# A change to a kernel

A Trainium2 kernel in raw Bass. Each change is traced through the code before it is run; then its result is given, and at the end why.

## The inputs

From the reference program:

~~~python
D_MODEL = 1024
BATCH = 1
SEQ = 256
DEPTH = 2
N_MIXERS = 2
HEAD_DIM = 64
FOX_HEADS = D_MODEL // HEAD_DIM
DIL_HEADS = D_MODEL // HEAD_DIM
DIL_CONFIGS = ((128, 1), (512, 4), (2048, 16))
N_DIL_GROUPS = len(DIL_CONFIGS)
ROPE_THETA = 500000.0
ROPE_DIM = HEAD_DIM // 4
D_FF = 2816
Q_BLOCK = 128
EPS = 1e-6
MACARON_WEIGHT = 0.5
N_SUBLAYERS = 3
N_FOX_LAYERS = (DEPTH + 1) // 2
N_DIL_LAYERS = DEPTH // 2
FOX_IN = 3 * FOX_HEADS * HEAD_DIM + FOX_HEADS
DIL_IN = N_DIL_GROUPS * 3 * DIL_HEADS * HEAD_DIM
D_MIX = D_MODEL
C_CONV = D_MIX // 4
NSA_HEADS = 4
C_NSA = NSA_HEADS * HEAD_DIM
C_SGU = D_MIX // 4
C_POOL = D_MIX // 4
CONV_K = 31
CMP_LEN = 32
CMP_STRIDE = 16
SEL_LEN = 64
SEL_TOPK = 16
WINDOW = 512
SGU_CHUNK = 128
SGU_GROUPS = 4
POOL_WINDOWS = (2, 4, 8, 16)
FFN_DIM = 2816
FFN_CONV_K = 3
ROPE_THETA_2 = 10000.0
RMS_EPS = 1e-6
LN_EPS = 1e-5
NEG_INF = -1e30
FORCE_SCORE = 1e6
N_IN = 2 * C_CONV + C_NSA + 6 * HEAD_DIM + 3 * NSA_HEADS + 2 * C_SGU + C_POOL
def setup_inputs(seed=0):
    out = dict(first_inputs(seed))
    for name, value in second_inputs(seed + 1).items():
        if name != "x":
            out[name + "_2"] = value
    return out
def setup_inputs(seed=0):
    import zlib
    import numpy as np
    out = dict(_drawn_inputs(seed))
    spreads = {}
    factors = {'mod_b': 3.858,
     'norm_g': 5.755,
     'fox_q_g': 8.0,
     'fox_k_g': 8.0,
     'dil_q_g': 8.0,
     'dil_k_g': 8.0,
     'conv_dw_b_2': 90.253,
     'conv_ln_b_2': 200.0,
     'nsa_pe_k_2': 64.0,
     'nsa_pe_v_2': 20.953,
     'sgu_ln_g_2': 24.744,
     'sgu_ln_b_2': 64.0,
     'norm_mix_pre_2': 5.233,
     'norm_mix_post_2': 6.956,
     'norm_ffn_pre_2': 4.793,
     'norm_ffn_post_2': 6.844,
     'conv_ln_g_2': 64.0,
     'nsa_ck_w1_2': 8.0,
     'nsa_ck_w2_2': 8.0,
     'nsa_cv_w1_2': 3.291,
     'sgu_b_2': 8.0,
     'pool_scale_2': 8.0,
     'ffn_conv_b_2': 8.0}
    for name, (base, spread) in spreads.items():
        noise = np.random.default_rng([zlib.crc32(name.encode()), seed]).standard_normal(out[name].shape)
        drawn = base * np.exp(spread * noise) if base else spread * noise
        out[name] = __import__('jax').numpy.asarray(drawn.astype(out[name].dtype))
    for name, factor in factors.items():
        out[name] = (out[name] * factor).astype(out[name].dtype)
    return out
~~~

## The kernel

This version passes the check below. Parts that the changes do not touch are left out, as marked.

~~~python
from contextlib import ExitStack
import numpy as np
import concourse.bass as bass
from concourse import mybir
F32 = mybir.dt.float32
F32R = mybir.dt.float32r
I32 = mybir.dt.int32
ALU = mybir.AluOpType
ACT = mybir.ActivationFunctionType
AX = mybir.AxisListType
P = 128
T = 256
NT = T // P
D = 1024
KC = D // P
LAYERS = 2
HEADS, HD = 16, 64
PAIRS = HEADS // 2
# ... lines 19 to 28 left out
GROUPS = 3
# ... lines 30 to 38 left out
EPS, LN_EPS = 1e-6, 1e-5
# ... lines 40 to 49 left out
PHASES = [("ffn0", UPQ + DOWNQ), ("fox", 4 * 6), ("fox_out", 8), ("ffn1", UPQ + DOWNQ),
          ("ffn2", UPQ + DOWNQ), ("dil", 4 * 6 * GROUPS), ("dil_out", 8), ("ffn3", UPQ + DOWNQ),
# ... lines 52 to 66 left out
FOX_END = {(what, i): 4 * j + 3 for j, (what, i) in enumerate(FOX_STEPS)}
FOX_QK = {6: 0, 10: 1, 18: 2, 25: 3}
FOX_S = {10: 0, 12: 1, 14: 2, 16: 3, 20: 4, 22: 5, 26: 6, 27: 7}
FOX_T = {11: 0, 13: 1, 15: 2, 17: 3, 21: 4, 23: 5, 27: 6, 28: 7}
FOX_V = {12: 0, 14: 1, 16: 2, 18: 3, 22: 4, 24: 5, 28: 6, 29: 7}
FOX_O = {23: (0, 0, 2, 4), 24: (1, 2, 4, 5), 26: (2, 4, 6, 6), 29: (3, 6, 7, 6), 30: (4, 7, 8, 7)}
# ... lines 73 to 78 stand in the diff
                  ("pool_s", LAYERS * 2), ("fc_w", LAYERS * 3 * 44), ("fc_b", LAYERS * 44), ("sgu_b", LAYERS * 4),
                  ("c", KC)]:
    COLS[_name] = NCOLS
    NCOLS += _n
ROWS, NROWS = {}, 0
for _name, _n in [("fox_q", HD), ("fox_k", HD), ("dil_q", GROUPS * HD), ("dil_k", GROUPS * HD), ("b_f", HEADS), ("inv_freq", ROPE_HALF)]:
    ROWS[_name] = NROWS
    NROWS += _n
KONST, NKONST = {}, 0
for _name, _n in [("ident", P), ("ones", P), ("ntri", T), ("eps", 1), ("ln_eps", 1), ("causal", T + P), ("dil", GROUPS * P)]:
# ... lines 89 to 99 left out
        self.eng, self.sem, self.n, self.it, self.per, self.start = eng, sem, 0, None, 0, 0
# ... lines 101 to 107 left out
        self.it, self.per, self.start = it, per, self.n
# ... lines 109 to 111 left out
def build(nc, a, out):
    ctx = ExitStack()
    with ctx:
# ... lines 115 to 120 left out
        sizes = [("ring", SLOTS * HALF), ("w_hi", SPLITS * QUARTER), ("hT", KC * T), ("h_hi", KC * T), ("arena", ARENA),
                 ("wf", WF), ("wf_hi", WF)]
        slab_at, slab_n = {}, 0
        for n_, w_ in sizes:
            slab_at[n_] = slab_n
# ... lines 126 to 128 left out
        def over(name, at, shape, dt=F32):
            return nc.alloc_sbuf_tensor_at(name, shape, dt, offset=slab_base + 4 * at)
        ring = over("ring", slab_at["ring"], [P, SLOTS, HALF])
        ring_lo = over("ring_lo", slab_at["ring"], [P, SLOTS, HALF], F32R)
        w_hi = over("w_hi", slab_at["w_hi"], [P, SPLITS, QUARTER], F32R)
        hT = over("hT", slab_at["hT"], [P, KC, T])
        h_lo = over("h_lo", slab_at["hT"], [P, KC, T], F32R)
        h_hi = over("h_hi", slab_at["h_hi"], [P, KC, T], F32R)
        arena = over("arena", slab_at["arena"], [P, ARENA])
        hid_hi = over("hid_hi", slab_at["arena"], [P, FC * T], F32R)
        hid_lo = over("hid_lo", slab_at["arena"] + FC * T, [P, FC * T], F32R)
        hid_whole = over("hid_whole", slab_at["arena"] + FC * T, [P, FC * T])
        wf = over("wf", slab_at["wf"], [P, KC, HEADS])
        wf_lo = over("wf_lo", slab_at["wf"], [P, KC, HEADS], F32R)
        wf_hi = over("wf_hi", slab_at["wf_hi"], [P, KC, HEADS], F32R)
        x = sb("x", [P, NT, D])
        xn = sb("xn", [P, NT, D])
        gate = sb("gate", [P, 3, D])
# ... lines 147 to 162 left out
        ps = ctx.enter_context(nc.psum_tensor("ps", [P, 8, 512], F32))
        psf = ps[:, :, :].rearrange("p b n -> p (b n)")
        ident = konst[:, KONST["ident"]:KONST["ident"] + P]
        ones = konst[:, KONST["ones"]:KONST["ones"] + P]
        ntri = konst[:, KONST["ntri"]:KONST["ntri"] + T]
# ... lines 168 to 173 left out
        fox_s = [arena[:, 6144 + i * FW:6144 + (i + 1) * FW] for i in range(2)]
        fox_p = [arena[:, 6144 + (2 + i) * FW:6144 + (3 + i) * FW] for i in range(2)]
        sel = arena[0:HEADS, 7680:7680 + HEADS * P]
        sel_r = over("sel_r", slab_at["arena"] + 7680, [HEADS, HEADS * P], F32R)[:, :]
# ... lines 178 to 183 stand in the diff
        assert FIRST == len(mod_first)
        a0 = 5632
        cq = arena[:, a0:a0 + 1024].rearrange("p (t n) -> p t n", t=NT)
        rot = arena[:, a0 + 1024:a0 + 1792].rearrange("p (t n) -> p t n", t=NT)
# ... lines 188 to 239 left out
        sq_ready, ss_ready, rs_ready, qk_read, qn_ready, qk_T, qk_copied, v_copied = [sem(n) for n in ("sq_ready", "ss_ready", "rs_ready", "qk_read", "qn_ready", "qk_T", "qk_copied", "v_copied")]
        s_done, max_ready, exp_ready, p_T, pT_dve, pT_act, o_sum, o_ready = [
            sem(n) for n in ("s_done", "max_ready", "exp_ready", "p_T", "pT_dve", "pT_act", "o_sum", "o_ready")]
# ... lines 243 to 255 left out
        def val(it, c, per=RING):
# ... lines 257 to 260 left out
        def _(sp):
            for q in range(FIRST):
                at = 0
                for part in mod_first[q]:
                    w = min(part.shape[1], STEP - at)
                    sp.dma_start(part[:, 0:w], a["mod"][q, :, at:at + w]).then_inc(first_in[q], 16)
# ... lines 267 to 284 left out
        def _(pool):
# ... lines 286 to 332 left out
            pool.dma_start(sel, a["sel"]).then_inc(late_in, 16)
# ... lines 334 to 339 left out
            pool.dma_start(gate[:, 0, 0:GROUPS * T], a["dil_mask"]).then_inc(late_in, 16)
# ... lines 341 to 355 left out
        def _(pe):
# ... lines 357 to 363 left out
            def quarter(q, it, per, lhs, out_of, first, last, ends=False):
# ... lines 365 to 367 left out
                for n, (i, tt) in enumerate(order):
                    hi = w_hi[:, buf, i * 512:(i + 1) * 512]
                    lo = ring_lo[:, slot, half + i * 512:half + (i + 1) * 512]
# ... lines 371 to 389 left out
            def up_turned(q, bank, it, per, fresh):
                for r in range(4):
# ... lines 392 to 395 left out
                    for i in range(2):
                        for b in range(4):
                            o = i * 512 + b * P
                            hi, lo = w_hi[:, buf, o:o + P], ring_lo[:, slot, half + o:half + o + P]
# ... lines 400 to 409 left out
            def down_last(q, count, parts, bank):
                for kk in (count - 2, count - 1):
                    low_part(q + kk, None, 0)
                for tt in range(NT):
                    for kk in (count - 2, count - 1):
                        slot, half, buf = ((q + kk) // 2) % SLOTS, ((q + kk) % 2) * QUARTER, (q + kk) % SPLITS
                        x_hi, x_lo = parts(kk, tt)
                        for i in range(2):
                            hi = w_hi[:, buf, i * 512:(i + 1) * 512]
                            lo = ring_lo[:, slot, half + i * 512:half + (i + 1) * 512]
# ... lines 420 to 446 left out
            def mod_cols(layer, subs, bank=0):
# ... lines 448 to 450 left out
                for s in subs:
                    for kind in range(2):
                        for c in range(KC):
# ... lines 454 to 456 left out
                            at = (s * 2 + kind) * KC + c
# ... lines 458 to 511 left out
            def fox():
# ... lines 513 to 526 left out
                def running_sums():
# ... lines 528 to 530 left out
                    nc.tensor.matmul(ps[0:HEADS, 5, P:T], lf[:, HEADS:2 * HEADS], ntri[:, 0:P], start=False, stop=True).then_inc(cum_sum, 1)
                def turn_qk(z):
# ... lines 533 to 535 left out
                    if z == 2:
                        pe.wait_ge(max_ready, 8)
# ... lines 538 to 545 left out
                def scores(p, turned):
                    pe.wait_ge(qk_copied, turned)
                    if p > 0:
                        pe.wait_ge(max_ready, 2 * p)
# ... lines 550 to 564 left out
                def turn_probs(p):
                    if p == 0:
                        pe.wait_ge(qk_copied, 2)
                    elif p < 7:
                        pe.wait_ge(o_ready, 2 * p)
                    if p == 6:
                        pe.wait_ge(oT_lo, 3)
                    for e in range(2):
                        pe.wait_ge(exp_ready, 2 * p + e + 1)
                        for b in range(3):
                            mm = nc.tensor.transpose(ps[:, PT_BANK[p] + e, b * P:(b + 1) * P], fox_p[e][:, b * P:(b + 1) * P], ident)
                        mm.then_inc(p_T, 1)
                def turn_out(i, c0, c1, bank):
                    pe.wait_ge(o_ready, 2 * c1)
                    pe.wait_ge(max_ready, 12)
                    for c in range(c0, c1):
                        for tt in range(NT):
                            o = (c - c0) * T + tt * P
                            mm = nc.tensor.transpose(ps[:, bank, o:o + P], xn[:, tt, c * P:(c + 1) * P], ident)
                    mm.then_inc(o_T, 1)
                def values(p):
                    for e in range(2):
                        h = 2 * p + e
                        pe.wait_ge(pT_dve, 2 * p + 2)
                        def v(tile):
                            return fox_v[:, tile * D + h * HD:tile * D + (h + 1) * HD]
                        for i in range(2):
                            nc.tensor.matmul(ps[:, PT_BANK[p] + e, FW + HD:FW + 2 * HD], fox_pT[e][:, i * P:(i + 1) * P], v(i), start=(i == 0), stop=(i == 1))
                        nc.tensor.matmul(ps[:, PT_BANK[p] + e, FW:FW + HD], fox_pT[e][:, 2 * P:3 * P], v(0), start=True, stop=True).then_inc(o_sum, 1)
# ... lines 594 to 619 left out
                for kk in range(KC):
                    i = [n for n, o in enumerate(FOX_O.values()) if o[1] <= kk < o[2]][0]
                    pe.wait_ge(oT_lo, i + 1)
                    down(BASE["fox_out"], kk, KC, h_parts, 0)
                    after(24 + kk)
# ... lines 625 to 640 stand in the diff
                    mm.then_inc(s_done, 1)
# ... lines 642 to 666 stand in the diff
                    if h < HEADS:
                        scores(h)
                    if 1 <= h <= HEADS:
                        turn_probs(h - 1)
                    if h >= 2:
                        values(h - 2)
            def attention_out(name, a_0, k):
                pe.wait_ge(o_ready, a_0 + HEADS)
                for b in range(4):
                    for cc in range(2):
                        for tt in range(NT):
                            c = 2 * b + cc
                            mm = nc.tensor.transpose(ps[:, b, cc * T + tt * P:cc * T + (tt + 1) * P], xn[:, tt, c * P:(c + 1) * P], ident)
# ... lines 680 to 686 left out
            def mixer(l):
# ... lines 688 to 697 left out
                def turn_gated():
                    pe.wait_ge(a_gated, l + 1)
                    for c in range(2):
                        for tt in range(NT):
                            o = c * T + tt * P
                            mm = nc.tensor.transpose(ps[:, 6, o:o + P], ac[:, tt, c * P:(c + 1) * P], ident)
                    mm.then_inc(a_T, 1)
                def turn_qk(group, bank):
                    for n in range(4):
                        b = 4 * group + n
                        for tt in range(NT):
# ... lines 709 to 712 left out
                            else:
                                at = 4 + b - 6 if b < 8 else b - 8
                                src = rot[:, tt, at * HD:(at + 1) * HD]
                            o = (n % 2) * T + tt * P
                            mm = nc.tensor.transpose(ps[0:HD, bank + n // 2, o:o + P], src, ident)
# ... lines 718 to 899 left out
        def _(act):
            tick = Tick(act, act_tick)
            def split(first, end, it=None, per=0):
                for q in range(first, min(end, QUARTERS)):
# ... lines 904 to 908 left out
                    nc.scalar.activation(w_hi[:, q % SPLITS, :], ring[:, half % SLOTS, (q % 2) * QUARTER:(q % 2 + 1) * QUARTER],
                                         ACT.Copy).then_inc(w_hi_ready, 1)
# ... lines 911 to 930 left out
            def norm_parts(m):
                if m < 6:
                    act.wait_ge(col_ready, min(m + 1, 5))
                for b in range(4):
                    act.wait_ge(norm_T, 4 * m + b + 1)
                    for c in (2 * b, 2 * b + 1):
                        src = ps[:, 4 + b, (c % 2) * T:(c % 2 + 1) * T]
                        if m < 6:
                            ins = nc.scalar.activation(h_hi[:, c, :], src, ACT.Identity, bias=modcol[:, m % 3, 0, c:c + 1],
                                                       scale=modcol[:, m % 3, 1, c:c + 1])
# ... lines 941 to 958 left out
            def keep_hi(f, j, it):
                act.wait_ge(h_ready, val(it, UPS * f + j + 1))
                o, half = val(it, j * 512, RING * 512), (j % 2) * 512
                nc.scalar.activation(hid_hi[:, bass.ds(o, 512)], wb[:, half:half + 512], ACT.Copy).then_inc(hid_hi_ready, 1)
# ... lines 963 to 998 left out
            def qkv(q0, z0, w0, bufs, groups):
                def group(it):
                    def at(c, per):
                        return c if it is None else it * per + c
                    def copy_qk(z, j):
                        act.wait_ge(qk_T, at(z + 1, 4))
                        buf = bufs["qT"] if j < 2 else bufs["kT"]
                        o = at((j % 2) * 1024, PAIRS * T)
                        nc.scalar.activation(buf[:, bass.ds(o, 1024)], psf[:, 6 * 512:8 * 512], ACT.Copy).then_inc(qk_copied, 1)
                    for j in range(6):
                        split_step(q0 + 4 * j, it, 24)
                        act.wait_ge(quarter_done, at(q0 + 4 * j + 4, 24))
                        b = UP_BANKS[j % 2]
                        if j < 4:
                            act.wait_ge(qk_read, at(z0 + j, 4))
                            nc.scalar.activation(wa[:, :], psf[:, b * 512:(b + 2) * 512], ACT.Square, scale=HD ** -0.5).then_inc(sq_ready, 1)
                            act.wait_ge(ss_ready, at(z0 + j + 1, 4))
# ... lines 1016 to 1025 left out
            def fox():
                def squares(z):
# ... lines 1028 to 1030 left out
                    nc.scalar.activation(wb[:, :], psf[:, b * 512:(b + 2) * 512], ACT.Copy).then_inc(qk_read, 1)
                    act.wait_ge(qk_read, z + 1)
                    nc.scalar.activation(wa[:, :], wb[:, :], ACT.Square, scale=HD ** -0.5).then_inc(sq_ready, 1)
# ... lines 1034 to 1036 left out
                def keep_v(i):
                    b = UP_BANKS[FOX_STEPS.index(("v", i)) % 2]
                    act.wait_ge(quarter_done, BASE["fox"] + FOX_END["v", i] + 1)
                    for tt in range(NT):
                        o = tt * D + i * 512
                        ins = nc.scalar.activation(fox_v[:, o:o + 512], ps[:, b + tt, :], ACT.Copy)
                    ins.then_inc(v_copied, 1)
                def keep_qk(z):
# ... lines 1045 to 1047 left out
                    nc.scalar.activation(fox_qT[:, o], ps[:, b, :], ACT.Copy, scale=HD ** -0.5)
                    nc.scalar.activation(fox_kT[:, o], ps[:, b + 1, :], ACT.Copy).then_inc(qk_copied, 1)
                def exps(p):
                    for e in range(2):
                        h = 2 * p + e
                        act.wait_ge(max_ready, h + 1)
                        if h >= 2:
                            act.wait_ge(p_T, h - 1)
                        for i, (lo, hi) in enumerate(((0, T), (T, FW))):
                            ins = nc.scalar.activation(fox_p[e][:, lo:hi], fox_s[e][:, lo:hi], ACT.Exp, scale=-1.0,
                                                       bias=nmax[:, e, i:i + 1], accum_out=lsum[:, h % 4, i:i + 1])
                        ins.then_inc(exp_ready, 1)
                def keep_out(i, c0, c1, bank):
                    act.wait_ge(o_T, i + 1)
                    nc.scalar.activation(h_hi[:, c0:c1, :].rearrange("p c t -> p (c t)"), ps[:, bank, 0:(c1 - c0) * T], ACT.Copy).then_inc(oT_hi, 1)
                for n in range(33):
# ... lines 1064 to 1066 left out
                    if n == 3:
                        act.wait_ge(f_abs, 1)
                        tick.mark(nc.scalar.activation(flog[:, 2, :], flog[:, 1, :], ACT.Exp, scale=-1.0))
                        tick.settle()
                        nc.scalar.activation(flog[:, 3, :], flog[:, 2, :], ACT.Ln, bias=1.0).then_inc(f_ln, 1)
                    if n == 8:
                        act.wait_ge(late_in, 16)
                        nc.scalar.activation(sel_r, sel, ACT.Copy).then_inc(sel_ready, 1)
# ... lines 1075 to 1083 left out
                    for what, i in done:
                        if what == "qk":
                            roots(i)
            def attention(G, a_0, bufs):
# ... lines 1088 to 1094 stand in the diff
                        if h >= 2:
                            act.wait_ge(p_T, a_0 + h - 1)
                        for i, (lo, hi) in enumerate(((0, S1), (S1, SW))):
                            ins = nc.scalar.activation(prob[h % 2][:, lo:hi], s[:, lo:hi], ACT.Exp, scale=-1.0,
                                                       bias=nmax[:, h % 2, i:i + 1], accum_out=lsum[:, h % 4, i:i + 1])
# ... lines 1100 to 1109 stand in the diff
                    nc.scalar.activation(h_hi[:, 2 * b:2 * b + 2, :].rearrange("p c t -> p (c t)"), ps[:, b, :], ACT.Copy).then_inc(oT_hi, 1)
                split(BASE[name] + 4, BASE[name] + 8 + LEAD - 1)
            def mixer(l):
                q0 = BASE[f"mix{l}"]
# ... lines 1114 to 1116 left out
                def exps(h):
# ... lines 1118 to 1121 left out
                    for k, (lo, hi) in enumerate(segs):
                        ins = nc.scalar.activation(nsaP[h % 2][:, lo:hi], nsaS[h % 2][:, lo:hi], ACT.Exp, scale=-1.0,
                                                   bias=nmax[:, h % 2, k:k + 1], accum_out=lsum[:, h % 4, k:k + 1])
                    ins.then_inc(nexp_ready, 1)
                def weighed(h):
# ... lines 1127 to 1129 left out
                    for k, (lo, hi) in enumerate(segs):
                        pr = nsaP[h % 2][:, lo:hi]
                        ins = nc.scalar.activation(pr, pr, ACT.Copy, scale=rsum[:, h % 2, k:k + 1])
# ... lines 1133 to 1138 left out
                nc.scalar.activation(cv[:, :, TAPS - 1:CVW], ps[:, 6, :].rearrange("p (c t) -> p c t", c=2), ACT.Copy).then_inc(cv_ready, 1)
                split(q0 + 9, q0 + 11)
                act.wait_ge(quarter_done, q0 + 8)
                nc.scalar.activation(cq[:, :, 0:C2], ps[:, bC:bC + 2, 0:C2], ACT.Copy, scale=HD ** -0.5)
                nc.scalar.activation(cq[:, :, C2:512], ps[:, bC:bC + 2, C2:512], ACT.Copy).then_inc(c_copied, 1)
                split(q0 + 11, q0 + 12)
                for g, (n, b) in enumerate(((0, bA), (2, bC), (1, 6))):
                    act.wait_ge(q_T, 3 * l + g + 1)
                    nc.scalar.activation(qkT[:, n * 1024:(n + 1) * 1024], psf[0:HD, b * 512:(b + 2) * 512], ACT.Copy).then_inc(qkT_ready, 1)
# ... lines 1148 to 1152 left out
                nc.scalar.activation(dv[:, :, :], ps[:, bD:bD + 2, 0:384], ACT.Copy).then_inc(d_copied, 1)
# ... lines 1154 to 1159 left out
                nc.scalar.activation(pT, ps[:, 7, :], ACT.Copy).then_inc(pool_copied, 1)
# ... lines 1161 to 1182 left out
                nc.scalar.activation(h_hi[:, 4:6, :].rearrange("p c t -> p (c t)"), ps[:, 6, :], ACT.Copy).then_inc(sgu_hi, 1)
# ... lines 1184 to 1187 left out
                nc.scalar.activation(h_hi[:, 2:4, :].rearrange("p c t -> p (c t)"), ps[:, 7, :], ACT.Copy).then_inc(no_hi, 1)
# ... lines 1189 to 1196 left out
                nc.scalar.activation(h_hi[:, 0:2, :], hT[:, 0:2, :], ACT.Copy).then_inc(conv_hi, 1)
# ... lines 1198 to 1221 left out
            nc.scalar.activation(wf_hi[:, :, :], wf[:, :, :], ACT.Copy).then_inc(wf_hi_ready, 1)
# ... lines 1223 to 1254 left out
        def _(dve):
# ... lines 1256 to 1291 left out
            def mod_begin(first, end):
                for q in range(first, end):
                    dve.wait_ge(first_in[q], 16 * len(mod_first[q]))
                    dst = accs[:, q * 512:(q + 1) * 512]
                    for k in range(KC):
                        at, part = k * 512, mod_first[q][0]
                        if at >= part.shape[1]:
                            at, part = at - part.shape[1], mod_first[q][1]
# ... lines 1300 to 1348 left out
            def update(u, end, s, weight, bank):
                w = (wa, wb)
                for tt, lo, hi in ((0, 0, D), (1, 0, 512), (1, 512, D)):
# ... lines 1352 to 1361 left out
                    v.tensor_tensor(x[:, tt, lo:hi], x[:, tt, lo:hi], w[tt][:, lo:hi], ALU.add).then_inc(x_half if hi == 512 else x_ready, 1)
            def update_normed(k, s, bank):
                w = (wa, wb)
                for tt in range(NT):
# ... lines 1366 to 1368 left out
                    for lo, hi in ((0, D),) if tt == 0 else ((0, 512), (512, D)):
# ... lines 1370 to 1373 left out
                        v.tensor_tensor(x[:, tt, lo:hi], x[:, tt, lo:hi], w[tt][:, lo:hi], ALU.add).then_inc(x_half if hi == 512 else x_ready, 1)
# ... lines 1375 to 1526 left out
            def qk(q0, z0, groups):
                def group(it):
                    def at(c, per):
                        return c if it is None else it * per + c
                    for j in range(4):
                        z, b = z0 + j, UP_BANKS[j % 2]
                        split_step(q0 + 4 * j, it, 24)
                        heads = psf[:, b * 512:(b + 2) * 512].rearrange("p (h d) -> p h d", d=HD)
                        qn = wb[:, :].rearrange("p (h d) -> p h d", d=HD)
                        dve.wait_ge(sq_ready, at(z + 1, 4))
                        v.tensor_reduce(ss16[:, :], wa[:, :].rearrange("p (h d) -> p h d", d=HD), AX.X, ALU.add).then_inc(ss_ready, 1)
                        dve.wait_ge(rs_ready, at(z + 1, 4))
                        tick.mark(v.reciprocal(rs16[:, :], rs16[:, :]))
                        tick.settle()
                        dve.wait_ge(qk_T, at(z, 4))
                        v.tensor_tensor(qn, heads, rs16[:, :].unsqueeze(2).broadcast_to([P, 16, HD]), ALU.mult).then_inc(qk_read, 1)
                        dve.wait_ge(qk_read, at(z + 1, 4))
# ... lines 1544 to 1564 left out
            def fox():
# ... lines 1566 to 1568 left out
                def normed(z):
                    heads = wb[:, :].rearrange("p (h d) -> p h d", d=HD)
# ... lines 1571 to 1581 left out
                def maxes(p):
                    causal = KONST["causal"]
                    for e in range(2):
# ... lines 1585 to 1588 left out
                        for i, (lo, hi) in enumerate(((0, T), (T, FW))):
                            ins = v.tensor_tensor_reduce(out=fox_s[e][:, lo:hi], in0=ps[:, 4 + e, lo:hi], in1=konst[:, causal + lo:causal + hi], scale=-1.0,
                                                         scalar=3.0e38, op0=ALU.add, op1=ALU.min, accum_out=nmax[:, e, i:i + 1])
                        ins.then_inc(max_ready, 1)
                def keep_pT(p):
                    for e in range(2):
                        h = 2 * p + e
                        dve.wait_ge(p_T, h + 1)
                        if h >= 2:
                            dve.wait_ge(o_sum, h - 1)
                        v.tensor_copy(fox_pT[e], ps[:, PT_BANK[p] + e, 0:FW]).then_inc(pT_dve, 1)
                def keep_out(i, c0, c1, bank):
                    dve.wait_ge(oT_hi, i + 1)
                    v.tensor_tensor(h_lo[:, c0:c1, :].rearrange("p c t -> p (c t)"), ps[:, bank, 0:(c1 - c0) * T],
                                    h_hi[:, c0:c1, :].rearrange("p c t -> p (c t)"), ALU.subtract).then_inc(oT_lo, 1)
                def out_heads(p):
                    for e in range(2):
                        h = 2 * p + e
                        dve.wait_ge(o_sum, h + 1)
# ... lines 1608 to 1610 left out
                        v.tensor_scalar(xn[:, 0, h * HD:(h + 1) * HD], ps[:, PT_BANK[p] + e, FW:FW + HD], rsum[:, e, 1:2], None, ALU.mult).then_inc(o_ready, 1)
# ... lines 1612 to 1637 left out
                        normed(z)
                        gained(z)
                    if n in FOX_MOD:
                        mod_nth(next(units))
# ... lines 1642 to 1653 stand in the diff
                    if h < HEADS:
# ... lines 1655 to 1674 stand in the diff
                for b in range(4):
                    dve.wait_ge(oT_hi, OT_FOX + b + 1)
                    two = slice(2 * b, 2 * b + 2)
                    v.tensor_tensor(h_lo[:, two, :].rearrange("p c t -> p (c t)"), ps[:, b, :],
                                    h_hi[:, two, :].rearrange("p c t -> p (c t)"), ALU.subtract).then_inc(oT_lo, 1)
                split(BASE[name] + 4, BASE[name] + 8 + LEAD - 1)
            def mixer(l):
# ... lines 1682 to 1685 left out
                tri = ntri[:, 0:P].unsqueeze(1).broadcast_to([P, 4, P])
# ... lines 1687 to 1691 left out
                def maxes(h):
# ... lines 1693 to 1696 left out
                    for k, (lo, hi, b, o) in enumerate(segs):
                        m = KONST2["nsa1"] + lo if lo < NS1 else KONST2["nsa0"] + lo - NS1
                        ins = v.tensor_tensor_reduce(out=nsaS[h % 2][:, lo:hi], in0=ps[:, (bC, bD)[h % 2] + b, o:o + hi - lo], in1=k2[:, m:m + hi - lo], scale=-1.0,
# ... lines 1700 to 1707 left out
                def take_probs(h):
# ... lines 1709 to 1712 left out
                    v.tensor_copy(nsaT[:, 0:768], psf[:, bA * 512:bA * 512 + 768])
# ... lines 1714 to 1813 left out
                v.tensor_tensor(flat(h_lo, 0), flat(hT, 0), flat(h_hi, 0), ALU.subtract).then_inc(conv_out, 1)
# ... lines 1815 to 1832 left out
            far = KONST["dil"]
# ... lines 1834 to 1845 left out
            qk(BASE["dil"], 4, GROUPS)
            split(BASE["dil_out"] + LEAD, BASE["dil_out"] + 4)
            dve.wait_ge(late_in, 32)
            attention(GROUPS, HEADS, dil_bufs, [gate[:, 0, 0:GROUPS * T], konst[:, far:far + GROUPS * P]])
# ... lines 1850 to 1864 left out
def _steps(w):
    n = w.shape[1] // 512
    return w.reshape(KC, P, n, 512).transpose(2, 1, 0, 3).reshape(n, P, STEP)
def _halves(steps):
    return steps.reshape(-1, P, 2, HALF).transpose(0, 2, 1, 3).reshape(-1, P, HALF)
def _down(w):
    n = w.shape[0] // (2 * P)
    return w.reshape(n, 2, P, D).transpose(0, 2, 1, 3).reshape(n, P, HALF)
def _gate_up(g, u):
    return _halves(_steps(np.stack([g.reshape(D, UPS, C2), u.reshape(D, UPS, C2)], axis=2).reshape(D, 2 * FF)))
def _fox_columns(w):
    at = {"q": 0, "k": HEADS * HD, "v": 2 * HEADS * HD}
    parts = []
    for what, i in FOX_STEPS:
        if what == "qk":
            parts += [w[:, at[c] + i * 256:at[c] + (i + 1) * 256] for c in "qk"]
# ... lines 1881 to 1886 stand in the diff
    t = np.arange(T)
    q, k = t[:, None], t[None, :]
    def tiles(seen):
        far = np.where(seen, np.float32(0), np.float32(-FAR)).astype(np.float32)
        return far[P:, :], far[:P, :P]
    causal = k <= q
    c1, c0 = tiles(causal)
    dil = [tiles(causal & ((q - k) % d == 0) & (q - k <= w)) for w, d in ((128, 1), (512, 4), (2048, 16))]
    eye = np.eye(P, dtype=np.float32)
    one = np.ones((P, P), np.float32)
    ntri = np.concatenate([-np.triu(one), -one], axis=1)
    first = [eye, one, ntri, one[:, :1] * np.float32(EPS), one[:, :1] * np.float32(LN_EPS), c1, c0] + [d[1] for d in dil]
    pool = []
    for w in POOLS:
        cnt = np.minimum(t + 1, w).astype(np.float32)[:, None]
        m = (np.where(causal & (q - k < w), np.float32(1), np.float32(0)) / cnt - np.eye(T, dtype=np.float32)).T.astype(np.float32)
        pool += [m[:P, :], m[P:, P:]]
    ends = np.arange(NCMP) * CMP_STRIDE + CMP_LEN - 1
    cmp_far = np.where(ends[None, :] <= q, np.float32(0), np.float32(-FAR)).astype(np.float32)
    inv = (np.float32(10000.0) ** (-np.arange(32, dtype=np.float32) * np.float32(2.0) / np.float32(HD))).astype(np.float32)
    ang = (t.astype(np.float32)[:, None] * inv[None, :]).astype(np.float32)
    def by_tile(v):
        return v.reshape(NT, P, -1).transpose(1, 0, 2).reshape(P, -1)
    late = (np.arange(P) >= CMP_LEN - 1).astype(np.float32)[:, None]
    second = pool + [c1, c1, c0, c0, cmp_far[:P], cmp_far[P:], by_tile(np.cos(ang)), by_tile(np.sin(ang)),
                     np.full((P, P), 1.0 / C2, np.float32), late]
    sel = np.repeat(np.eye(HEADS, dtype=np.float32), P, axis=1)
    cat = lambda parts: np.ascontiguousarray(np.concatenate(parts, axis=1), np.float32)
    return cat(first), cat(second), cat([d[0] for d in dil]), sel
def kernel(x, c, positions, mod_w, mod_b, norm_g, ffn_w_gate, ffn_w_up, ffn_w_down, fox_w_in, fox_b_f,
           fox_q_g, fox_k_g, fox_w_out, dil_w_in, dil_q_g, dil_k_g, dil_w_out, norm_mix_pre_2,
           norm_mix_post_2, norm_ffn_pre_2, norm_ffn_post_2, w_in_2, w_out_2, conv_dw_w_2, conv_dw_b_2,
           conv_ln_g_2, conv_ln_b_2, nsa_pe_k_2, nsa_pe_v_2, nsa_ck_w1_2, nsa_ck_w2_2, nsa_cv_w1_2,
           nsa_cv_w2_2, sgu_ln_g_2, sgu_ln_b_2, sgu_w_2, sgu_b_2, pool_w_2, pool_scale_2, ffn_up_2,
           ffn_conv_w_2, ffn_conv_b_2, ffn_down_2):
    import concourse.bacc as bacc
    from concourse.bass_utils import run_bass_kernel_spmd as run
    qkv = HEADS * HD
    parts = []
    for i in range(LAYERS):
        for j in range(2):
# ... lines 1928 to 1934 stand in the diff
        w = np.asarray(w_in_2)[l]
        kv = [w[:, 768 + HD * i:768 + HD * (i + 1)] for i in range(6)]
        order = [w[:, 0:512], w[:, 512:768], kv[2], kv[4], kv[0], kv[1], w[:, 1676:1932], kv[3], kv[5], w[:, 1152:1164],
                 np.zeros((D, 512 - 396), w.dtype), w[:, 1164:1676]]
        up = np.asarray(ffn_up_2)[l]
        wo = np.asarray(w_out_2)[l].reshape(KC, P, D)[list(MIX_CHUNKS)].reshape(D, D)
        parts += [_halves(_steps(np.concatenate(order, axis=1))), _down(wo),
                  _gate_up(up[:, :FF], up[:, FF:]), _down(np.asarray(ffn_down_2)[l])]
    konst, konst2, dil_mask, sel = _constants()
    inv_freq = np.float32(500000.0) ** (-(np.arange(ROPE_HALF, dtype=np.float32) * np.float32(2.0) / np.float32(2 * ROPE_HALF)))
    as_np = np.asarray
    cols = np.concatenate([_columns(as_np(v)) for v in (
        mod_b, norm_g, norm_mix_pre_2, norm_ffn_pre_2, conv_dw_w_2, conv_dw_b_2, conv_ln_g_2, conv_ln_b_2,
        pool_scale_2, ffn_conv_w_2, ffn_conv_b_2, sgu_b_2, c)], axis=1)
    rows = np.concatenate([as_np(v).reshape(-1) for v in (fox_q_g, fox_k_g, dil_q_g, dil_k_g, fox_b_f)] + [inv_freq.astype(np.float32)])
    mb = as_np(mod_b).reshape(LAYERS, 3, 3, D)
    post = [as_np(norm_mix_post_2), as_np(norm_ffn_post_2)]
    wide = np.concatenate([mb[0, :, 2], mb[1, :, 2]] + [post[k][l:l + 1] for l in range(LAYERS) for k in range(2)], axis=0)
    w1 = [as_np(v).reshape(LAYERS, CMP_LEN, HD, HD).transpose(0, 2, 1, 3).reshape(LAYERS, HD, CMP_LEN * HD) for v in (nsa_ck_w1_2, nsa_cv_w1_2)]
    nsaw = np.concatenate(w1 + [as_np(nsa_ck_w2_2), as_np(nsa_cv_w2_2), as_np(nsa_pe_k_2).transpose(0, 2, 1), as_np(nsa_pe_v_2).transpose(0, 2, 1)], axis=2)
    mixw = np.concatenate(
        [as_np(sgu_w_2).transpose(0, 3, 1, 2).reshape(LAYERS, P, 4 * P),
         as_np(pool_w_2).reshape(LAYERS, 2, 2, HD, HD).transpose(0, 2, 3, 1, 4).reshape(LAYERS, P, 2 * HD)] +
        [np.broadcast_to(as_np(v)[:, None, :], (LAYERS, P, C2)) for v in (sgu_ln_g_2, sgu_ln_b_2)], axis=2)
    arrays = {
        "stream": np.concatenate(parts, axis=0),
        "mod": np.concatenate([_steps(as_np(mod_w)[i]) for i in range(LAYERS)], axis=0),
        "cols": cols, "rows": rows, "wide": wide, "konst": konst, "konst2": konst2, "dil_mask": dil_mask, "sel": sel,
        "wf": as_np(fox_w_in)[0][:, 3 * qkv:].reshape(KC, P, HEADS).transpose(1, 0, 2),
        "x": as_np(x)[0].reshape(NT, P, D).transpose(1, 0, 2),
        "pos": as_np(positions)[0].reshape(NT, P).T,
# ... lines 1966 to 1973 left out
    out = nc.dram_tensor("out", (T, D), F32, kind="ExternalOutput").ap()
    build(nc, a, out)
    r = run(nc, [arrays], core_ids=[0])
    return r.results[0]["out"].reshape(1, T, D)
~~~

## The check

Each version is built for the chip and then run in the instruction-level simulator with its race detector on. The run must end, and the outputs must be finite and agree with the reference within bounds. A version can fail by a data race, a semaphore race, a deadlock, NaN or inf, wrong values, a read of memory that it has not written, or a refusal by the build. The simulator fills memory that was never written with NaN and refuses most reads of bytes that still belong to an earlier tile. The race detector takes semaphore waits and drains, with what follows from them, as order. Queue order serves between TensorE's matmuls and transposes, except in the row-tile case below; on another engine it does not order a compute instruction's write after an earlier compute instruction's read, whatever the distance. It also counts as data races, when nothing orders them, two engines on one PSUM bank and 32-partition quadrant, reads included; two matmuls from different row tiles of one tiling mode into one bank and quadrant; and two Pool instructions in which different Q7 cores both read or both write the same 16 partitions, the cores being counted from each operand's start partition. A wait on an engine's compute instruction covers its earlier compute instructions. Most reads of SBUF or PSUM bytes last written under another tensor's name are refused, padding included.

## Change 1, to the kernel above

~~~diff
--- before.py
+++ after.py
@@ -73,6 +73,10 @@
 FOX_MOD = (0, 1, 2, 3, 5, 6, 7, 9, 10, 11, 12, 13, 14, 15, 17, 18, 19, 20, 21, 22, 24, 25)
 PT_BANK = (6, 6, 6, 6, 6, 6, 6, 4)
 OT_FOX = len(FOX_O)
+DIL_W = GROUPS * (T + P)
+DIL_S = [[(i * DIL_W + (0, GROUPS * P)[i], T), (i * DIL_W + (GROUPS * T, 0)[i], P)] for i in range(2)]
+DIL_PT = 2 * DIL_W
+DIL_O = [7 * 512 + i * P for i in range(4)]
 COLS, NCOLS = {}, 0
 for _name, _n in [("mod_b", LAYERS * 72), ("norm_g", LAYERS * 24), ("mix_pre", LAYERS * 8), ("ffn_pre", LAYERS * 8),
                   ("conv_w", LAYERS * TAPS * 2), ("conv_b", LAYERS * 2), ("conv_g", LAYERS * 2), ("conv_lb", LAYERS * 2),
@@ -178,6 +182,7 @@
         fox_pT = [arena[:, 9728 + i * FW:9728 + (i + 1) * FW] for i in range(2)]
         ncum_hi = over("ncum_hi", slab_at["arena"] + 10496, [HEADS, T], F32R)
         ncum_lo = over("ncum_lo", slab_at["arena"] + 10496 + T, [HEADS, T], F32R)
+        dil_pT = over("dil_pT", slab_at["hT"], [P, DIL_W])[:, :]
         dil_bufs = dict(qT=arena[:, 0:6144], kT=arena[:, 6144:12288], v=arena[:, 12288:18432], s=arena[:, 18432:23040])
         mod_first = [[arena[:, 0:STEP]], [arena[:, STEP:2 * STEP]], [arena[:, A0 + 2048:A0 + 2048 + STEP]],
                      [arena[:, A0 + 2048 + STEP:A0 + MODQ * 512], wa[:, :]]]
@@ -625,16 +630,16 @@
             def attention(G, a_0, qk_all, v_all, bufs):
                 SW = G * (T + P)
                 prob = [bufs["s"][:, SW * (1 + i):SW * (2 + i)] for i in range(2)]
-                probT = bufs["s"][:, 3 * SW:4 * SW]
+                probT = [bufs["s"][:, 3 * SW:4 * SW], dil_pT]
                 pe.wait_ge(qk_copied, qk_all)
                 pe.wait_ge(v_copied, v_all)
                 def scores(h):
-                    q0 = (h % 2) * HD
-                    if h > 0:
-                        pe.wait_ge(max_ready, a_0 + h)
-                    for tile, at, keys in ((1, 0, T), (0, 1024, P)):
-                        for g in range(G):
+                    if h > 1:
+                        pe.wait_ge(max_ready, a_0 + h - 1)
+                    for tile, (at, keys) in ((1, DIL_S[h % 2][0]), (0, DIL_S[h % 2][1])):
+                        for g in ((0, 1, 2), (1, 0, 2))[1 - tile]:
                             o = at + g * keys
+                            q0 = (h + g) % 2 * HD
                             col = g * PAIRS * T + (h // 2) * T
                             mm = nc.tensor.matmul(psf[:, o:o + keys], bufs["qT"][q0:q0 + HD, col + tile * P:col + tile * P + P],
                                                   bufs["kT"][q0:q0 + HD, col:col + keys], start=True, stop=True)
@@ -642,25 +647,23 @@
                 def turn_probs(h):
                     pe.wait_ge(exp_ready, a_0 + h + 1)
                     pe.wait_ge(pT_dve, a_0 + h)
-                    if G > 1:
-                        pe.wait_ge(pT_act, h)
+                    pe.wait_ge(pT_act, h)
                     for b in range(3 * G):
-                        mm = nc.tensor.transpose(psf[:, 1536 + b * P:1536 + (b + 1) * P], prob[h % 2][:, b * P:(b + 1) * P], ident)
+                        mm = nc.tensor.transpose(psf[:, DIL_PT + b * P:DIL_PT + (b + 1) * P], prob[h % 2][:, b * P:(b + 1) * P], ident)
                     mm.then_inc(p_T, 1)
                 def values(h):
                     pe.wait_ge(pT_dve, a_0 + h + 1)
-                    if G > 1:
-                        pe.wait_ge(pT_act, h + 1)
-                    if h >= 2:
-                        pe.wait_ge(o_ready, a_0 + h - 1)
-                    o = (6 + h % 2) * 512
+                    pe.wait_ge(pT_act, h + 1)
+                    if h >= 4:
+                        pe.wait_ge(o_ready, a_0 + h - 3)
+                    o = DIL_O[h % 4]
                     def v(g, tile):
                         return bufs["v"][:, g * 2048 + tile * D + h * HD:g * 2048 + tile * D + (h + 1) * HD]
                     for i in range(2 * G):
-                        nc.tensor.matmul(psf[:, o + HD:o + 2 * HD], probT[:, i * P:(i + 1) * P], v(i // 2, i % 2),
+                        nc.tensor.matmul(psf[:, o + HD:o + 2 * HD], probT[h % 2][:, i * P:(i + 1) * P], v(i // 2, i % 2),
                                          start=(i == 0), stop=(i == 2 * G - 1))
                     for i in range(G):
-                        mm = nc.tensor.matmul(psf[:, o:o + HD], probT[:, (2 * G + i) * P:(2 * G + i + 1) * P], v(i, 0),
+                        mm = nc.tensor.matmul(psf[:, o:o + HD], probT[h % 2][:, (2 * G + i) * P:(2 * G + i + 1) * P], v(i, 0),
                                               start=(i == 0), stop=(i == G - 1))
                     mm.then_inc(o_sum, 1)
                 for h in range(HEADS + 2):
@@ -1088,7 +1091,7 @@
                 SW, S1 = G * (T + P), G * T
                 s = bufs["s"]
                 prob = [s[:, SW * (1 + i):SW * (2 + i)] for i in range(2)]
-                probT = s[:, 3 * SW:4 * SW]
+                probT = [s[:, 3 * SW:4 * SW], dil_pT]
                 for h in range(HEADS + 1):
                     if h < HEADS:
                         act.wait_ge(max_ready, a_0 + h + 1)
@@ -1100,10 +1103,9 @@
                         ins.then_inc(exp_ready, 1)
                     if h >= 1:
                         act.wait_ge(p_T, a_0 + h)
-                        if h >= 2:
-                            act.wait_ge(o_sum, a_0 + h - 1)
-                        if G > 1:
-                            nc.scalar.activation(probT[:, 512:1024], psf[:, 2048:2560], ACT.Copy).then_inc(pT_act, 1)
+                        if h >= 3:
+                            act.wait_ge(o_sum, a_0 + h - 2)
+                        nc.scalar.activation(probT[(h - 1) % 2][:, 640:SW], psf[:, DIL_PT + 640:DIL_PT + SW], ACT.Copy).then_inc(pT_act, 1)
             def attention_out(k, name):
                 for b in range(4):
                     act.wait_ge(o_T, OT_FOX + b + 1)
@@ -1642,12 +1644,12 @@
             def attention(G, a_0, bufs, masks):
                 SW, S1 = G * (T + P), G * T
                 s = bufs["s"]
-                probT = s[:, 3 * SW:4 * SW]
+                probT = [s[:, 3 * SW:4 * SW], dil_pT]
                 def out_head(h):
                     dve.wait_ge(o_sum, a_0 + h + 1)
                     tick.mark(v.reciprocal(rsum[:, h % 2, 0:2], lsum[:, h % 4, 0:2]))
                     tick.settle()
-                    o = (6 + h % 2) * 512
+                    o = DIL_O[h % 4]
                     v.tensor_scalar(xn[:, 1, h * HD:(h + 1) * HD], psf[:, o + HD:o + 2 * HD], rsum[:, h % 2, 0:1], None, ALU.mult)
                     v.tensor_scalar(xn[:, 0, h * HD:(h + 1) * HD], psf[:, o:o + HD], rsum[:, h % 2, 1:2], None, ALU.mult).then_inc(o_ready, 1)
                 for h in range(HEADS + 2):
@@ -1655,20 +1657,15 @@
                         dve.wait_ge(s_done, a_0 + h + 1)
                         if h > 0:
                             dve.wait_ge(exp_ready, a_0 + h)
-                        for i, (lo, hi, at) in enumerate(((0, S1, 0), (S1, SW, 1024))):
+                        for i, (lo, hi, at) in enumerate(((0, S1, DIL_S[h % 2][0][0]), (S1, SW, DIL_S[h % 2][1][0]))):
                             ins = v.tensor_tensor_reduce(out=s[:, lo:hi], in0=psf[:, at:at + hi - lo], in1=masks[i], scale=-1.0,
                                                          scalar=3.0e38, op0=ALU.add, op1=ALU.min, accum_out=nmax[:, h % 2, i:i + 1])
                         ins.then_inc(max_ready, 1)
                     if 1 <= h <= HEADS:
                         dve.wait_ge(p_T, a_0 + h)
-                        if h >= 2:
-                            dve.wait_ge(o_sum, a_0 + h - 1)
-                        if G == 1:
-                            ins = v.tensor_copy(probT[:, 0:SW], psf[:, 1536:1536 + SW])
-                        else:
-                            v.tensor_copy(probT[:, 0:512], psf[:, 1536:2048])
-                            ins = v.tensor_copy(probT[:, 1024:SW], psf[:, 2560:1536 + SW])
-                        ins.then_inc(pT_dve, 1)
+                        if h >= 3:
+                            dve.wait_ge(o_sum, a_0 + h - 2)
+                        v.tensor_copy(probT[(h - 1) % 2][:, 0:640], psf[:, DIL_PT:DIL_PT + 640]).then_inc(pT_dve, 1)
                     if h >= 2:
                         out_head(h - 2)
             def attention_out(k, name):
@@ -1881,6 +1878,10 @@
         else:
             parts.append(w[:, at["v"] + i * 512:at["v"] + (i + 1) * 512])
     return np.concatenate(parts, axis=1)
+def _dil_columns(w):
+    heads = w.reshape(D, GROUPS, 3, PAIRS, 2, HD)
+    swapped = heads[:, 1, 0:2, :, ::-1]
+    return np.concatenate([heads[:, 0:1].reshape(D, -1), swapped.reshape(D, -1), heads[:, 1, 2].reshape(D, -1), heads[:, 2].reshape(D, -1)], axis=1)
 def _columns(v):
     return v.reshape(-1, P).T
 def _constants():
@@ -1928,7 +1929,7 @@
             ffn = [_gate_up(np.asarray(ffn_w_gate)[i, j], np.asarray(ffn_w_up)[i, j]), _down(np.asarray(ffn_w_down)[i, j])]
             if j == 1:
                 parts += [_halves(_steps(_fox_columns(np.asarray(fox_w_in)[0]))), _down(np.asarray(fox_w_out)[0])] if i == 0 else \
-                         [_halves(_steps(np.asarray(dil_w_in)[0])), _down(np.asarray(dil_w_out)[0])]
+                         [_halves(_steps(_dil_columns(np.asarray(dil_w_in)[0]))), _down(np.asarray(dil_w_out)[0])]
             parts += ffn
     at = [0, 256, 512, 768, 1152, 1164, 1420, 1676, 1932]
     for l in range(LAYERS):
~~~

### Trace

1. The hunks in order.
- Constants: `DIL_W = 3 * 384 = 1152`, `DIL_S`, `DIL_PT = 2304`, `DIL_O = [3584, 3712, 3840, 3968]`; all are PSUM column offsets except `DIL_W`, which is also a width, and the key counts paired with the offsets in `DIL_S`.
- Allocation: `dil_pT`, F32 `[P, 1152]`, over the `hT` slab.
- PE `scores`: the `max_ready` wait loosened by one head, new offsets, group order, `q0` depending on `g`.
- PE `turn_probs`, `values`: new PSUM offsets, two `probT` buffers, `o_ready` loosened to four heads.
- ACT: copies the last 512 columns of the transposed probabilities; `o_sum` wait loosened.
- DVE: `out_head` offsets, score read offsets, copy of the first 640 columns, `o_sum` wait loosened.
- Host: `_dil_columns` swaps the heads of each pair in q and k of group 1.

2. The PSUM layout, with 512 fp32 columns per bank. `DIL_S[0] = [(0, 256), (768, 128)]`: tile 1 takes 0..767 and tile 0 takes 768..1151, so even heads use banks 0, 1 and the first 128 columns of bank 2. `DIL_S[1] = [(1536, 256), (1152, 128)]`: tile 0 takes 1152..1535 (bank 2) and tile 1 takes 1536..2303 (bank 3 and half of bank 4). Transposed probabilities take 2304..3455: the second half of bank 4, bank 5, and 384 columns of bank 6. Outputs take bank 7. Does any matmul cross a bank? Score blocks start at 0, 256, 512, 768, 896, 1024 or 1152, 1280, 1408, 1536, 1792, 2048. Each ends by its bank's end. The transposes start at multiples of 128. No output crosses, and the byte ranges do not overlap.

3. Does the host swap agree with `q0 = (h + g) % 2 * HD`? The weights reshape to (D, 3, 3, 8, 2, 64); only `heads[:, 1, 0:2, :, ::-1]` is reversed, so head 0 of group 1 has q and k on rows 64..127. For h=0 the values of `q0` are 0, 64, 0 for g = 0, 1, 2. For h=1 they are 64, 0, 64, which again selects head 1. V stays unswapped and `v(g, tile)` still uses `h * HD`. The concatenation order g0, q/k of g1, v of g1, g2 keeps the column positions. The values are right.

4. The row tiles inside one `scores` call. With h=0, tile 1 selects order (0, 1, 2). The matmuls are g=0 from rows 0..63 into 0..255 of bank 0, then g=1 from rows 64..127 into 256..511 of bank 0, then g=2 from rows 0..63 into bank 1. Is there anything between the first two? The body is one `nc.tensor.matmul` per trip with no wait; the only earlier waits are `qk_copied` and `v_copied`. Both have K=64 and M=128, so they are one tiling mode with different row tiles, writing the same bank over all four quadrants. The Trainium skill's PSUM page says that two TensorE writes from different row tiles into one bank and quadrant collide, and queue order is stated not to serve there. This is met in head 0, in its first two matmuls, on every schedule.

5. Does the order (1, 0, 2) avoid it for tile 0? For h=0: g=1 from rows 64 to 896 (bank 1), g=0 from rows 0 to 768 (bank 1), g=2 from rows 0 to 1024 (bank 2). The first follows tile 1's g=2 (rows 0, bank 1), another row-tile change in one bank. For h=1, tile 1 writes g=0 from rows 64 at 1536 and g=1 from rows 0 at 1792, both bank 3. The order therefore closes nothing.

6. PE against DVE in bank 2. DVE head 0 waits `s_done` at `a_0 + 1` and reads 768..1151, touching bank 2 at 1024..1151. PE at h=1 has `if h > 1` false, so it writes 1152..1535 of bank 2 without waiting for `max_ready`. At h=8 PE waits `max_ready >= a_0 + 7`, which covers heads 0..6, while DVE may be reading head 7 at 1152..1535. PE then writes 1024..1151. The wait covers byte reuse but not bank sharing, so this is a second conflict.

7. ACT against DVE in bank 5. After `p_T` at `a_0 + 1`, ACT runs its copy of `DIL_PT + 640 .. DIL_PT + SW`, which is 2944..3455. DVE runs `v.tensor_copy(... psf[:, DIL_PT:DIL_PT + 640])`, which is 2304..2943. Bank 5 is 2560..3071: DVE reads 2560..2943 and ACT reads 2944..3071. Both wait only for the transposes, and for `o_sum` from h=3; neither waits for the other. Reads count, so this is a third conflict. The split at 640 is not a bank boundary.

8. Bank 7. Beside the copies of head h, `values(h)` waits only for `o_ready >= a_0 + h - 3`, and that from h=4. At h=1, PE writes 3712..3839 after the copies of head 1, while DVE may be in `out_head(0)` reading 3584..3711. Before the change consecutive heads used banks 6 and 7. DVE takes `out_head(0)` in loop trip 2, after its `probT` copy for head 1, exactly when PE may begin `values(1)`. The bank is shared unordered. The columns themselves are separate, and finished heads lose only `has_written` bits, so no stored value changes by that clearing.

9. Bank 4 has a similar pair: scores of h=3 write 2048..2303 after `max_ready >= a_0 + 2`. Can DVE still be copying head 1's 2304..2943? PE reaches `scores(3)` after `values(1)`, which waits `pT_dve >= a_0 + 2`, so head 1's copy is over. `turn_probs(2)` is issued after `scores(3)`, so no copy for head 2 is active either. Score reads of odd head 1 against `turn_probs(0)` are different: DVE reads 1536..2303 while PE's transposes of head 0 write 2304..2559, with only `exp_ready >= a_0 + 1` and the copy counters waited. Bank 4 is another possible conflict.

10. The new buffer. Odd heads write `dil_pT` columns 0..639 by DVE and 640..1151 by ACT, under that name. `values` reads it after `pT_dve >= a_0 + h + 1` and `pT_act >= h + 1`, so every read byte is written. It is 1152 columns inside `hT`'s `KC * T = 2048`. Reuse for head 3 happens in trip h=4, with `o_sum >= a_0 + 2`, which covers `values(1)`. The earlier projection reads of `h_lo` precede the score and probability work on PE. At the end, `h_lo` is rewritten after `oT_hi`, itself behind the `o_ready` wait for all heads. No refusal arises here.

11. Counts and legality. `pT_act` rises once per head; PE waits h and h+1, which still match. Each `mm.then_inc` remains on a last matmul. The fp32 SBUF and PSUM operands are legal for ACT and DVE, and no Pool instruction touches PSUM. A cyclic wait is not created, since every changed wait is looser.

12. Weighing: nothing printed suggests a build refusal or a stop before the dilated attention. There the adjacent matmuls of head 0 into bank 0 from row tiles 0 and 64 are certain and come first. The unordered accesses in banks 2, 4 and 5 follow, with bank 7 after. The forecast is a data race by PSUM bank conflict, although the numbers would otherwise be right.

Verdict before the run: it fails with a data race (chance of passing: 3 in 100).

### Result

The version failed with a data race.

~~~text
PsumBankConflict: PSUM bank conflict (core 0): PE WRITE(ps) and the earlier PE WRITE(ps) both use PSUM bank 0, partitions 0-31, and nothing orders them: the earlier instruction is PE instruction #5761 and engine PE is only synchronized with PE instructions through #5760. PSUM collision: two Tensor Engine matmuls from different row tiles (stationary operands at SBUF partitions 0 and 64, tiling mode 64x128) write the same PSUM bank quadrant (partitions 0-127 and 0-127) without ordering. The PE array runs different row tiles of one tiling mode concurrently; on trn2 this is NRT error 1004 (PSUM_COLLISION) at 4 or more fp32 columns per matmul and silently wrong sums at 1-2 columns.
Prior Instruction I-4070 :  PE Matmult wait:S[v_copied]>=8 out=[dt.float32@ps_set:[[4096, 128], [1, 256]]] in=[dt.float32@arena_55_set+6144:[[23040, 64], [1, 256]], dt.float32@arena_55_set+128:[[23040, 64], [1, 128]]] start_tensor_calc=True stop_tensor_calc=True tile_size=(64, 128) tile_position=(0, 0) 
Current Instruction I-4071 :  PE Matmult out=[dt.float32@ps_set+256:[[4096, 128], [1, 256]]] in=[dt.float32@arena_55_set+1482752:[[23040, 64], [1, 256]], dt.float32@arena_55_set+1476736:[[23040, 64], [1, 128]]] start_tensor_calc=True stop_tensor_calc=True tile_size=(64, 128) tile_position=(64, 0) 
~~~

## Trying a fix

Step 4 found it: I-4070 and I-4071 are `scores(0)`, g=0 and g=1, SBUF partitions 0 and 64, columns 0 and 256 of PSUM bank 0. The repair must give each bank one row tile per head, and also separate the bank sharings of steps 5 to 9.

~~~diff
--- before.py
+++ after.py
@@ -75,7 +75,8 @@
 OT_FOX = len(FOX_O)
 DIL_W = GROUPS * (T + P)
-DIL_S = [[(i * DIL_W + (0, GROUPS * P)[i], T), (i * DIL_W + (GROUPS * T, 0)[i], P)] for i in range(2)]
-DIL_PT = 2 * DIL_W
-DIL_O = [7 * 512 + i * P for i in range(4)]
+DIL_S = [(0, T), (GROUPS * T + P, P)]
+DIL_G = ((2, 0, 1), (0, 1, 2))
+DIL_PT = 4 * 512 - P
+DIL_O = [(6 + i % 2) * 512 + i // 2 * P for i in range(4)]
 COLS, NCOLS = {}, 0
 for _name, _n in [("mod_b", LAYERS * 72), ("norm_g", LAYERS * 24), ("mix_pre", LAYERS * 8), ("ffn_pre", LAYERS * 8),
@@ -635,10 +636,11 @@
                 pe.wait_ge(v_copied, v_all)
                 def scores(h):
-                    if h > 1:
-                        pe.wait_ge(max_ready, a_0 + h - 1)
-                    for tile, (at, keys) in ((1, DIL_S[h % 2][0]), (0, DIL_S[h % 2][1])):
-                        for g in ((0, 1, 2), (1, 0, 2))[1 - tile]:
-                            o = at + g * keys
-                            q0 = (h + g) % 2 * HD
+                    if h > 0:
+                        pe.wait_ge(max_ready, a_0 + h)
+                    for tile, (at, keys) in ((1, DIL_S[0]), (0, DIL_S[1])):
+                        for i in ((0, 1, 2), (0, 2, 1))[tile]:
+                            g = DIL_G[tile][i]
+                            o = at + i * keys
+                            q0 = (h + g // 2) % 2 * HD
                             col = g * PAIRS * T + (h // 2) * T
                             mm = nc.tensor.matmul(psf[:, o:o + keys], bufs["qT"][q0:q0 + HD, col + tile * P:col + tile * P + P],
@@ -655,6 +657,6 @@
                     pe.wait_ge(pT_dve, a_0 + h + 1)
                     pe.wait_ge(pT_act, h + 1)
-                    if h >= 4:
-                        pe.wait_ge(o_ready, a_0 + h - 3)
+                    if h >= 2:
+                        pe.wait_ge(o_ready, a_0 + h - 1)
                     o = DIL_O[h % 4]
                     def v(g, tile):
@@ -664,5 +666,5 @@
                                          start=(i == 0), stop=(i == 2 * G - 1))
                     for i in range(G):
-                        mm = nc.tensor.matmul(psf[:, o:o + HD], probT[h % 2][:, (2 * G + i) * P:(2 * G + i + 1) * P], v(i, 0),
+                        mm = nc.tensor.matmul(psf[:, o:o + HD], probT[h % 2][:, (2 * G + i) * P:(2 * G + i + 1) * P], v(DIL_G[0][i], 0),
                                               start=(i == 0), stop=(i == G - 1))
                     mm.then_inc(o_sum, 1)
@@ -1658,5 +1660,5 @@
                         if h > 0:
                             dve.wait_ge(exp_ready, a_0 + h)
-                        for i, (lo, hi, at) in enumerate(((0, S1, DIL_S[h % 2][0][0]), (S1, SW, DIL_S[h % 2][1][0]))):
+                        for i, (lo, hi, at) in enumerate(((0, S1, DIL_S[0][0]), (S1, SW, DIL_S[1][0]))):
                             ins = v.tensor_tensor_reduce(out=s[:, lo:hi], in0=psf[:, at:at + hi - lo], in1=masks[i], scale=-1.0,
                                                          scalar=3.0e38, op0=ALU.add, op1=ALU.min, accum_out=nmax[:, h % 2, i:i + 1])
@@ -1881,6 +1883,6 @@
 def _dil_columns(w):
     heads = w.reshape(D, GROUPS, 3, PAIRS, 2, HD)
-    swapped = heads[:, 1, 0:2, :, ::-1]
-    return np.concatenate([heads[:, 0:1].reshape(D, -1), swapped.reshape(D, -1), heads[:, 1, 2].reshape(D, -1), heads[:, 2].reshape(D, -1)], axis=1)
+    swapped = heads[:, 2, 0:2, :, ::-1]
+    return np.concatenate([heads[:, 0:2].reshape(D, -1), swapped.reshape(D, -1), heads[:, 2, 2].reshape(D, -1)], axis=1)
 def _columns(v):
     return v.reshape(-1, P).T
@@ -1897,5 +1899,5 @@
     one = np.ones((P, P), np.float32)
     ntri = np.concatenate([-np.triu(one), -one], axis=1)
-    first = [eye, one, ntri, one[:, :1] * np.float32(EPS), one[:, :1] * np.float32(LN_EPS), c1, c0] + [d[1] for d in dil]
+    first = [eye, one, ntri, one[:, :1] * np.float32(EPS), one[:, :1] * np.float32(LN_EPS), c1, c0] + [dil[g][1] for g in DIL_G[0]]
     pool = []
     for w in POOLS:
~~~

Groups 0 and 1 take banks 0 and 2, group 2 bank 1, so each bank sees one row tile per head. `max_ready` and `o_ready` order reuse; score double buffering goes, as bank-separate halves do not fit. Probabilities start at 1920, so 640 ends at bank 5. Row tiles still alternate and both `probT` buffers stay. The reordered mask and values must agree, and left-out uses of the `hT` slab or a hidden use of `dil` could still fail, but that seems unlikely. Chance of passing: 85 in 100.

The patched version passed the check.

The run confirms the patch as a whole, no hunk alone and not on a chip. It cures the fault: score banks see one row tile per head, and the restored waits order reuse. It gives up double-buffered scores; four output slots bring no overlap beyond two banks. "must give each bank one row tile": a real wait would also serve. "Row tiles still alternate": each head's last two score matmuls share one.

## Why change 1 failed

The deciding rule is on the Trainium skill's PSUM page and in the message: queue order does not serve between different row tiles of one tiling mode in one bank and quadrant. Before the change, `q0 = (h % 2) * HD` kept one row tile per head, and `max_ready` at `a_0 + h` separated heads. A chip is harmed too: each of the two writes is far wider than the 4 fp32 columns from which error 1004 is raised.

The trace in hindsight. The forecast before the run of change 1 was right, by the reported pair; step 4 decided it.

Step 9 is false at "PE reaches `scores(3)` after `values(1)`". Trip 3 issues `scores(3)`, `turn_probs(2)`, `values(1)`, so only `values(0)` precedes it, and the copy count waited for by then is `pT_dve` at `a_0 + 1`. DVE's copy of head 1 from 2304..2559 may still run while PE writes 2048..2303: another bank 4 conflict, which no run reported.

No run reported the conflicts of steps 6 to 8 or the other one in step 9 either. The patched version has none of them. Scores stay in banks 0 to 2 with `max_ready` at `a_0 + h`. Transposed probabilities start at 1920, so DVE copies from banks 3 and 4 and ACT from bank 5. Outputs alternate banks 6 and 7 with `o_ready` at `a_0 + h - 1`.

To carry over. When a change makes a matmul's operand start partition vary inside a loop, list row tile, PSUM bank and quadrants for each matmul, since different row tiles of one tiling mode need different banks, different quadrants or, between them, a real wait or an explicit drain. When it packs regions of several engines tightly, repeat the list by bank and quadrant instead of by column.
